# A change to a kernel

A Trainium2 kernel in raw Bass. Each change is traced through the code before it is run; then its result is given, and at the end why.

## The inputs

From the reference program:

~~~python
D_MODEL = 1024
BATCH = 1
SEQ = 2048
DEPTH = 1
DEC_BATCH = 1
DEC_SEQ = 32
PAST_LEN = 2048
CHUNK = 64
POOL_WINDOWS = (2, 4, 8, 16)
N_POOL_GROUPS = 4
POOL_GROUP_DIM = 128
POOL_WIDTH = N_POOL_GROUPS * POOL_GROUP_DIM
POOL_OUT_GROUP = D_MODEL // N_POOL_GROUPS
POOL_BUF = max(POOL_WINDOWS) - 1
N_HEADS = 8
N_KV_HEADS = 2
HEAD_DIM = 64
Q_GROUP = N_HEADS // N_KV_HEADS
ATTN_WIDTH = N_HEADS * HEAD_DIM
KV_WIDTH = N_KV_HEADS * HEAD_DIM
WINDOW = 128
WINDOW_CHUNKS = WINDOW // CHUNK
ROPE_DIM = HEAD_DIM // 4
ROPE_THETA = 500000.0
D_FF = 4 * D_MODEL
RMS_EPS = 1e-6
IN_WIDTH = POOL_WIDTH + ATTN_WIDTH + 2 * KV_WIDTH + 2 * D_MODEL
kernel_name = "hybrid_pool_swa_sink_streaming_step"
_drawn_inputs = setup_inputs
def setup_inputs(seed: int = 0) -> dict:
    key = jax.random.key(seed)
    ks = jax.random.split(key, 20)
    f32 = jnp.float32
    kv_buf = min(WINDOW, PAST_LEN)
    n = lambda k, s, sc: jax.random.normal(k, s, f32) * sc
    return {
        "x_prompt": n(ks[0], (BATCH, SEQ, D_MODEL), 1.0),
        "x_sample": n(ks[1], (DEC_BATCH, DEC_SEQ, D_MODEL), 1.0),
        "cache_k": n(ks[2], (DEPTH, DEC_BATCH, kv_buf, N_KV_HEADS, HEAD_DIM), 1.0),
        "cache_v": n(ks[3], (DEPTH, DEC_BATCH, kv_buf, N_KV_HEADS, HEAD_DIM), 1.0),
        "state_pool": n(ks[4], (DEPTH, DEC_BATCH, POOL_BUF, POOL_WIDTH), 1.0),
        "norm_mix": 1.0 + n(ks[5], (DEPTH, D_MODEL), 0.02),
        "w_in": n(ks[6], (DEPTH, D_MODEL, IN_WIDTH), D_MODEL ** -0.5),
        "sinks": n(ks[7], (DEPTH, N_HEADS), 0.5),
        "w_pool": n(ks[8], (DEPTH, N_POOL_GROUPS, POOL_GROUP_DIM, POOL_OUT_GROUP), POOL_GROUP_DIM ** -0.5),
        "pool_scale": 1.0 + n(ks[9], (DEPTH, D_MODEL), 0.02),
        "w_attn_up": n(ks[10], (DEPTH, ATTN_WIDTH, D_MODEL), ATTN_WIDTH ** -0.5),
        "w_out": n(ks[11], (DEPTH, D_MODEL, D_MODEL), D_MODEL ** -0.5),
        "norm_mlp": 1.0 + n(ks[12], (DEPTH, D_MODEL), 0.02),
        "w_up": n(ks[13], (DEPTH, D_MODEL, D_FF), D_MODEL ** -0.5),
        "w_down": n(ks[14], (DEPTH, D_FF, D_MODEL), D_FF ** -0.5),
        "norm_final": 1.0 + n(ks[15], (D_MODEL,), 0.02),
    }
def setup_inputs(seed=0):
    import zlib
    import numpy as np
    out = dict(_drawn_inputs(seed))
    spreads = {}
    factors = {'sinks': 8.0, 'pool_scale': 6.159, 'norm_mlp': 3.367, 'norm_final': 2.844}
    for name, (base, spread) in spreads.items():
        noise = np.random.default_rng([zlib.crc32(name.encode()), seed]).standard_normal(out[name].shape)
        drawn = base * np.exp(spread * noise) if base else spread * noise
        out[name] = __import__('jax').numpy.asarray(drawn.astype(out[name].dtype))
    for name, factor in factors.items():
        out[name] = (out[name] * factor).astype(out[name].dtype)
    return out
~~~

## The kernel

This version passes the check below. Parts that the changes do not touch are left out, as marked.

~~~python
from contextlib import ExitStack
import numpy as np
import concourse.bass as bass
from concourse import mybir
F32 = mybir.dt.float32
F32R = mybir.dt.float32r
ALU = mybir.AluOpType
ACT = mybir.ActivationFunctionType
AX = mybir.AxisListType.X
P = 128
D = 1024
KD = D // P
SEQ, DEC = 2048, 32
TB = 512
NB = SEQ // TB
CH = 64
NC = TB // CH
NT = TB // P
HD = 64
NJ = 4
# ... lines 21 to 25 left out
DFF = 4096
NQ = DFF // D
WIDTH = P * KD
CMAX = TB + DEC
# ... lines 30 to 32 left out
EPS = 1e-6
SCALE = HD ** -0.5
# ... lines 35 to 42 stand in the diff
UNITS = M_MLP + 2 * KD * NQ
AO_WIDTH = (NJ + 1) * P
RAW = 4
K_HALF = TB // 2 + CH
ROT = HD // 4
PARTNERS = [(p + ROT // 2) % ROT if p < ROT else p for p in range(32)]
# ... lines 49 to 55 stand in the diff
PHASES = 2 * NQ
ORDER = [(0, 1), (0, 5), (1, 1), (1, 5), (0, 2), (1, 2), (0, 6), (0, 3), (1, 6), (1, 3), (0, 7), (1, 7), (2, 5), (0, 4),
         (2, 2), (1, 4), (2, 1), (3, 5), (3, 1), (3, 2), (2, 6), (2, 3), (3, 6), (3, 3), (2, 7), (3, 7), (2, 4), (3, 4)]
NT7 = len(ORDER)
TOKENS = PHASES * NT7
RING = 8
QUAD = {1: 0, 5: 1, 3: 2, 7: 3, 6: 4, 2: 5, 4: 6}
SUM = {5: 0, 6: 1, 7: 2, 3: 3}
SPLIT_PHASES = (0, 2, 4, 6, 7)
WIN = [("qkv", 0), ("qkv", 2), ("qkv", 4), ("xp", 0), ("xp", 2)] + [("gp", m) for m in (0, 2, 4, 6)] + [
    ("ga", m) for m in (0, 2, 4, 6)]
NPAIR = len(WIN)
GATES = NPAIR - 4
# ... lines 69 to 75 left out
        at = 7 * (GATES + m // 2) + 9.2 + 2 * (m % 2)
# ... lines 77 to 81 left out
MTOK = [tok for _, tok in mixer_tokens()]
NM = len(MTOK)
TT = NM + TOKENS
def place_of(key):
    return next(i for i, at in enumerate(KEYS) if at >= key)
ATT_AT = [place_of(31 + 4 * n) for n in range(NC + 2)]
# ... lines 88 to 103 stand in the diff
          y0, y123, k_new, v_new, p_new, k_old_out, v_old_out, ks_new, vs_new, ps_new):
    with ExitStack() as ctx:
        def sem(name):
            return ctx.enter_context(nc.semaphore(name))
        class Signal:
            def __init__(self, name, items):
                self.sem = sem(name)
                self.count = {item: n + 1 for n, item in enumerate(items)}
        def cols(b):
            return CMAX if b == 0 else TB
# ... lines 114 to 120 left out
        def place(name, shape, at, dt=F32):
# ... lines 122 to 126 left out
        hT = own("hT", [P, KD, CMAX])
# ... lines 128 to 130 left out
        rms, acc = own("rms", [P, CMAX]), own("acc", [P, CMAX])
# ... lines 132 to 158 left out
        wring = place("wring", [P, RING, 2, QW], at_w, F32R)
# ... lines 160 to 164 left out
        work = place("work", [P, 5, CMAX], at_z)
# ... lines 166 to 178 left out
        def mix_set(p):
            return x_set if p % 2 else mid_set if p < GATES else att_set
        n_split = len(SPLIT_PHASES) * PAIRS
        sums_d = nc.dram_tensor("weight_sums", [PHASES * PAIRS, P, 4, QW], F32, kind="Internal").ap()
        split_d = nc.dram_tensor("weight_split", [n_split, P, 3, 2, QW], F32, kind="Internal").ap()
        mix_sums_d = nc.dram_tensor("mix_sums", [NPAIR, P, QW], F32, kind="Internal").ap()
        mix_split_d = nc.dram_tensor("mix_split", [NPAIR, P, 3, 2, QW], F32, kind="Internal").ap()
# ... lines 186 to 192 left out
        g_mix, p_scale, g_mlp, g_fin = (vec[:, i * KD:(i + 1) * KD] for i in range(4))
        eps = eps_tile[:, :]
        smax, negm, sinkd, esink, rsum, den, rden = (columns[:, i, :] for i in range(7))
        prod = [ctx.enter_context(nc.psum_tensor(f"prod{i}", [P, 2, 512], F32)) for i in range(2)]
        auxA = ctx.enter_context(nc.psum_tensor("auxA", [P, 2, 512], F32))
        auxB = ctx.enter_context(nc.psum_tensor("auxB", [P, 2, 512], F32))
        def pview(t, b):
            return t[:, 0:2, 0:CMAX // 2] if b == 0 else t[:, 0:1, 0:TB]
        def sview(ap, b):
            return ap[:, 0:cols(b)].rearrange("p (s n) -> p s n", s=2 if b == 0 else 1)
        def f(ap):
            return ap.bitcast(F32)
# ... lines 205 to 243 left out
        ring_in = [sem(f"ring_in{i}") for i in range(RING)]
        set_out = [sem(f"set_out{i}") for i in range(2)]
        mix_out = [sem(f"mix_out{i}") for i in range(2)]
# ... lines 247 to 250 left out
        down_added = sem("down_added")
# ... lines 252 to 257 left out
        def tile_at(kind, b, k):
            if kind == "x" or (kind, b) == ("h", 0):
                return k
            return ORD[k] if kind == "h" or b == 0 else FK[k]
        s_sq = Signal("squared", [(*n, k) for n in norms for k in range(KD)])
# ... lines 263 to 270 left out
        s_fg = Signal("final_gained", [(b, tile_at("f", b, k)) for b in blocks[:-1] for k in range(KD)])
# ... lines 272 to 295 left out
        s_gz = Signal("gate_scaled", [(0, kind, m) for kind in ("gp", "ga") for m in range(KD)])
# ... lines 297 to 302 left out
        s_mH = Signal("merged_high", tiles)
        s_mL = Signal("merged_low", tiles)
        s_h = Signal("h_added", [(b, m) for b in blocks for m in (range(KD) if b == 0 else ORD)])
        pairs = [(p,) for p in range(PHASES * PAIRS)]
        split_pairs = [(p,) for (p,) in pairs if p // PAIRS in SPLIT_PHASES]
        s_S = Signal("weights_summed", pairs)
# ... lines 309 to 315 stand in the diff
        gain_pairs = [(*n, j) for n in gained for j in range(PAIRS)]
        s_xr = Signal("x_normed", [(b, m) for b in later for m in ORD])
        s_g = Signal("gained", [(*n, m) for n in gained for m in ORD])
# ... lines 319 to 335 left out
        s_add = Signal("down_product_added", [(b, q, j, r) for b in later for q in range(NQ) for j, r in ORDER if r != 2])
        def wait(eng, signal, *item):
            eng.wait_ge(signal.sem, signal.count[item])
# ... lines 339 to 342 left out
        raw_at, raw_count, raw_free = {}, {}, {}
        at, landed, holder = 0, [0] * (2 * RAW), {}
        for item in splits:
            width = 1 if item[0] == "tok" else 2
            slot = at % (2 * RAW)
# ... lines 348 to 354 left out
        for b in later:
            for i in range(TT):
                if presplit(i):
                    landed[((b - 1) * TT + i) % RING] += 16
                    ring_count[b, i] = landed[((b - 1) * TT + i) % RING]
        set_count, landed = {}, [0, 0]
        for p in range(PHASES * PAIRS):
# ... lines 362 to 368 stand in the diff
                found += [(b + 1, i) for i in range(max(lo - TT, 0), hi - TT) if not presplit(i)]
# ... lines 370 to 372 left out
        def ring_slot(b, i):
            return ((b - 1) * TT + i) % RING
        def wait_split_low(eng, *item):
            eng.wait_ge(w_low, split_no[item])
        def wait_raw(eng, *item):
            eng.wait_ge(raw_in[raw_at[item]], raw_count[item])
# ... lines 379 to 388 left out
        def wait_place(eng, b, i):
            eng.wait_ge(prod_done, UNITS + (b - 1) * TT + i + 1)
        def wait_token(eng, b, t):
            wait_place(eng, b, NM + t)
        def hid(q, i):
            return 8 * q + i + 1
        def inverse(kind, b):
            return acc if kind == "f" or (kind == "x" and b > 0) else rms
        def squares_bank(kind, b):
            return (kind == "h" and b > 0) or (kind == "x" and b > 1) or (kind == "f" and b > 0)
        def squares(kind, b, k):
            if (kind, b) == ("x", 0):
                return hT[:, k, :]
# ... lines 402 to 407 stand in the diff
            def raw_place_free(*item):
                for before in raw_free[item]:
                    wait_split_low(sp, *before)
                    if before[0] == "plain":
                        wait(sp, s_S, before[2] // 2)
                    if before[0] == "mix" and MIXER[before[2]][0] in ("qkv", "xp", "gp", "ga"):
                        wait(sp, s_MS, WIN.index((MIXER[before[2]][0], MIXER[before[2]][1] // 2 * 2)))
            def load_mixer_unit(i):
                raw_place_free("mix", 0, i)
                w, slot = unit_width(i), raw_at["mix", 0, i]
                sp.dma_start(raw[:, slot // 2, 0:w], weights[i, :, 0:w]).then_inc(raw_in[slot], 16)
            def load_plain_unit(n):
                raw_place_free("plain", 0, n)
                slot = raw_at["plain", 0, n]
                sp.dma_start(raw[:, slot // 2, :], weights[plain_row(n), :, :]).then_inc(raw_in[slot], 16)
            def quarter(row, half):
                return weights[row, :, half * QW:(half + 1) * QW]
            def raw_source(i):
                if i >= NM:
                    ph, k = divmod(i - NM, NT7)
                    j, r = ORDER[k]
                    if r in (1, 2, 4):
                        return quarter(mlp_row(ph // 2, ph % 2, j + PAIRS if r == 4 else j), r != 1)
                    return sums_d[ph * PAIRS + j, :, SUM[r], :]
# ... lines 432 to 438 stand in the diff
                return weights[row, :, NJ * P:AO_WIDTH] if tok[0] == "pool" else weights[row, :, 0:NJ * P]
            def load_raw_token(b, i):
                raw_place_free("tok", b, i)
# ... lines 442 to 456 stand in the diff
                sp.dma_start(xT[:, k, :], x0[:, k, :]).then_inc(x_first[k], 16)
            load_mixer_unit(1)
            sp.dma_start(cst[:, :], consts).then_inc(const_in, 16)
            load_mixer_unit(2)
            sp.dma_start(rope_0[:, :, 0:TB], tables[:, :, 0:TB]).then_inc(rope_in, 16)
            sp.dma_start(rope_0[:, :, TB:CMAX], tables[:, :, SEQ:SEQ + DEC]).then_inc(rope_in, 16)
# ... lines 463 to 479 left out
            for b in later:
                for i in range(-RING if b == 1 else 0, TT):
                    if (b, i) == (1, -RING):
                        for p in (NPAIR - 2, NPAIR - 1):
                            sp.wait_ge(mix_out[p % 2], mix_count(p))
                    if (b, i) == (1, 4 - RING):
                        sp.wait_ge(set_out[0], set_count[PHASES * PAIRS - 2])
                    for at in raw_tokens(b, ahead - (b - 1) * TT, i + 14):
                        load_raw_token(*at)
# ... lines 489 to 504 stand in the diff
                    t = i - NM
                    if b + 1 < NB and 0 <= t < NT7 and t % 3 == 2 and t // 3 < KD:
                        k = t // 3
                        if k == 0:
                            wait(sp, s_h, b, KD - 1)
                        sp.dma_start(xT[:, k, 0:TB], x123[b, :, k, :]).then_inc(x_in, 16)
            sp.wait_ge(copy_out, 32)
        @block.tensor
        def _(pe):
# ... lines 514 to 711 left out
            def mixer(b):
                for i, tok in enumerate(MTOK):
# ... lines 714 to 717 left out
                    if tok[0] == "att":
# ... lines 719 to 725 stand in the diff
                    if i in ATT_AT:
                        attention(b, ATT_AT.index(i))
            def plain_up(q):
                for i in range(KD):
                    if i >= 2:
                        pe.wait_ge(relu_done, hid(q, i - 2))
# ... lines 732 to 742 left out
            def plain_down(q):
                for i in range(KD):
                    if i >= 2:
                        pe.wait_ge(down_added, hid(q, i - 2))
                    else:
                        pe.wait_ge(relu_done, hid(q, KD - 2 + i))
                    wait_split_low(pe, "plain", 0, 16 * q + KD + i)
                    wslot = wm[:, i % 2]
                    for n, k in enumerate(ORD):
                        if i == 0:
# ... lines 753 to 759 stand in the diff
                j, r = ORDER[k]
                i = NM + ph * NT7 + k
# ... lines 762 to 834 left out
        def _(act):
            def copy(out, in_, scale=1.0):
                return nc.scalar.activation(out, in_, ACT.Copy, scale=scale)
            def split_high(i):
                wait_raw(act, "mix", 0, i)
                w = unit_width(i)
                copy(wm[:, i % 2, 0, 0:w], raw[:, raw_at["mix", 0, i] // 2, 0:w]).then_inc(w_high, 1)
            def split_high_plain(n):
                wait_raw(act, "plain", 0, n)
                copy(wm[:, n % 2, 0, :], raw[:, raw_at["plain", 0, n] // 2, :]).then_inc(w_high, 1)
            def split_high_token(b, i):
# ... lines 846 to 854 stand in the diff
                    if k == 0:
                        wait(act, s_sum, *norms[at - 1])
                        if kind == "f" and b + 1 < NB:
                            wait(act, s_xr, b + 1, ORD[KD - 1])
                    if k >= 2:
                        wait(act, s_acc, kind, b, k - 1)
                elif at and k >= 2:
                    wait(act, s_acc, kind, b, max(1, k - 2))
                elif at:
                    wait(act, s_acc, *norms[at - 1], KD - 1)
                nc.scalar.activation(sview(squares(kind, b, k), b if kind != "x" or b == 0 else 1),
                                     sview(src[:, tile_at(kind, b, k), :], b if kind != "x" or b == 0 else 1),
                                     ACT.Square).then_inc(s_sq.sem, 1)
# ... lines 868 to 871 left out
            def gained_high(kind, b, k):
                src, gain = (xT, g_mix) if kind == "x" else (hT, g_mlp)
# ... lines 874 to 924 left out
            def merged_high(b, m):
                if (b, m) == (0, 0):
                    act.wait_ge(mix_out[0], mix_count(GATES - 1))
                if b > 0 and m == 0:
                    wait(act, s_pL, b, G - 1)
                wait(act, s_mrg, b, m)
                copy(midH[:, m, 0:cols(b)], hT[:, m, 0:cols(b)], 0.5).then_inc(s_mH.sem, 1)
# ... lines 932 to 943 left out
            def gain(kind, b, m):
                j = m % PAIRS
                src, by = (xT, g_mix) if kind == "x" else (hT, g_mlp)
                if kind == "x":
                    wait(act, s_xr, b, m)
                    if b > 1 and m in (0, 1):
                        wait(act, s_L2, b - 1, NQ - 1, m + 2)
                elif m == 0:
                    wait(act, s_gat, b, KD - 1)
                    wait(act, s_pL, b, G - 1)
                if m < PAIRS and j >= 2:
                    wait(act, s_gL5, kind, b, j - 2)
                to = z(j, 0, 2) if m < PAIRS else z(j, 3, 7, 3)
                copy(to, halves(src[:, m, 0:TB]), by[:, m:m + 1]).then_inc(s_g.sem, 1)
            def gain_high(kind, b, m):
                j = m % PAIRS
                if m < PAIRS:
                    wait(act, T1_of[kind], kind, b, j)
                    copy(n7H[:, 0:2, j, :], z(j, 1, 3)).then_inc(s_gH2.sem, 1)
                else:
                    wait(act, T4_of[kind], kind, b, j)
                    copy(n7H[:, 2:7, j, :], z(j, 3, 8)).then_inc(s_gH5.sem, 1)
            def mix_sums_high(p):
                s_, high, _ = mix_set(p)
                wait(act, s_MS, p)
                if p >= 2:
# ... lines 970 to 976 stand in the diff
                wait(act, s_MH, p)
                act.dma_start(mix_split_d[p, :, :, 0, :], f(high[:, :, :])).then_inc(mix_out[p % 2], 16)
                wait(act, s_ML, p)
                act.dma_start(mix_split_d[p, :, :, 1, :], f(low[:, :, :])).then_inc(mix_out[p % 2], 16)
            def step_0(i):
# ... lines 982 to 989 left out
                if kind == "qkv" and m <= NJ:
                    if m == NJ:
                        wait(act, s_q, 0, 0)
                    copy(sview(work[:, Q_TILE[m % NJ], :], 0), pview(prod[i % 2], 0)).then_inc(s_tmp.sem, 1)
                if kind == "gp":
                    wait(act, s_gz, 0, "gp", m)
                    gate = hT[:, m, :]
                    nc.scalar.activation(gate, gate, ACT.Tanh, scale=0.5).then_inc(s_gp.sem, 1)
                if kind == "ga":
                    wait(act, s_gz, 0, "ga", m)
                    gate = work[:, m % 2, :]
                    nc.scalar.activation(gate, gate, ACT.Tanh, scale=0.5).then_inc(s_ga.sem, 1)
                if kind == "ao":
                    merged_high(0, m)
                if kind == "out":
                    wait(act, s_h, 0, m)
                    gained_high("h", 0, m)
                    square("h", 0, m, hT)
                if i == 6:
                    copy_v(0)
# ... lines 1010 to 1019 stand in the diff
                    store_carry(0)
            def tanh(out, in_):
                return nc.scalar.activation(out, in_, ACT.Tanh, scale=0.5)
            def win_step(b, p, r):
                kind, m = WIN[p]
                first, second = mix_tiles(p)
# ... lines 1026 to 1049 left out
            def win_gate(b, p, r):
                kind, m = WIN[p]
                if kind in ("gp", "ga"):
                    done = s_gp if kind == "gp" else s_ga
                    first, second = mix_tiles(p)
# ... lines 1055 to 1060 left out
            def mixer_step(b, i):
# ... lines 1062 to 1069 left out
                if tok[0] == "out" and tok[2]:
                    m = ORD[tok[1]]
                    wait(act, s_h, b, m)
# ... lines 1073 to 1079 stand in the diff
                if i == TRANSPOSE_AT:
                    copy_v(b)
                    if b == NB - 1:
# ... lines 1083 to 1089 left out
            def sums_high(p):
                st, split = p % 2, p // PAIRS in SPLIT_PHASES
                s_, high, _ = mlp_sets[st]
# ... lines 1093 to 1098 left out
            def sums_out(p):
                ph = p // PAIRS
# ... lines 1101 to 1135 left out
            def plain_down(q):
                for i in range(KD):
# ... lines 1138 to 1157 stand in the diff
                    wait(act, s_L2, b, q, j - 2)
                elif q > 0:
# ... lines 1160 to 1162 left out
                copy(z(j, 1, 2), bank_a(j).unsqueeze(1)).then_inc(s_z1.sem, 1)
# ... lines 1164 to 1184 left out
            def up_step(b, q, k):
# ... lines 1186 to 1237 left out
                if k == 27:
                    square_z3(b, q, 2)
                    high5(b, q, 3)
                    high2(b, q, 2)
# ... lines 1242 to 1253 stand in the diff
                    if k == 2:
                        act.wait_ge(x_in, 16 + 128 * b)
                    square("x", b + 1, k // 3, xT)
                if q < NQ - 1:
                    return
                if b + 1 < NB:
# ... lines 1260 to 1269 stand in the diff
            for k in range(KD):
                act.wait_ge(x_first[k], 16)
# ... lines 1272 to 1276 left out
            for b in blocks:
                if b == 0:
# ... lines 1279 to 1281 left out
                    sums_high(0)
                    for q in range(NQ):
# ... lines 1284 to 1289 stand in the diff
                for i in range(NM):
                    wait_place(act, b, i)
                    mixer_step(b, i)
                for q in range(NQ):
                    for k in range(NT7):
                        wait_token(act, b, 2 * q * NT7 + k)
# ... lines 1296 to 1307 left out
        def _(dve):
# ... lines 1309 to 1323 left out
            def split_low_token(b, i):
                dve.wait_ge(w_high, split_no["tok", b, i])
                slot, w = wring[:, ring_slot(b, i)], token_width(i)
# ... lines 1327 to 1330 left out
            def add_square(kind, b, k):
                wait(dve, s_sq, kind, b, k)
                n = cols(b)
                if k == 1:
                    if (kind, b) == ("f", 0):
                        wait(dve, s_xr, 1, ORD[KD - 1])
                    tt(acc[:, 0:n], squares(kind, b, 0)[:, 0:n], squares(kind, b, 1)[:, 0:n], ALU.add).then_inc(s_acc.sem, 1)
                elif k > 1:
                    wait(dve, s_acc, kind, b, k - 1)
                    tt(acc[:, 0:n], acc[:, 0:n], squares(kind, b, k)[:, 0:n], ALU.add).then_inc(s_acc.sem, 1)
            def invert(kind, b):
                r = inverse(kind, b)[:, 0:cols(b)]
# ... lines 1343 to 1349 stand in the diff
                    ins.then_inc(s_r.sem, 1)
            def gained_low(kind, b, k):
                src, gain = (xT, g_mix) if kind == "x" else (hT, g_mlp)
# ... lines 1353 to 1425 left out
            def xp_out(m):
                src, to = pview(prod[m % 2], 0), xb_0[:, m, :]
# ... lines 1428 to 1435 stand in the diff
                wait(dve, s_gp, b, m)
                h = sview(hT[:, m, :], b)
                up = pview(auxA if m % 2 else auxB, 0) if b == 0 else auxB[:, m % 2:m % 2 + 1, :]
                stt(out=h, in0=h, scalar=1.0, in1=up, op0=ALU.add, op1=ALU.mult).then_inc(s_pool.sem, 1)
            def merge(b, m):
# ... lines 1441 to 1447 stand in the diff
                stt(out=hT[:, m, 0:n], in0=hT[:, m, 0:n], scalar=p_scale[:, m:m + 1], in1=t[:, 0:n],
                    op0=ALU.mult, op1=ALU.add).then_inc(s_mrg.sem, 1)
            def merged_low(b, m):
                n = cols(b)
                wait(dve, s_mH, b, m)
                stt(out=midL[:, m, 0:n], in0=hT[:, m, 0:n], scalar=0.5, in1=f(midH[:, m, 0:n]),
                    op0=ALU.mult, op1=ALU.subtract).then_inc(s_mL.sem, 1)
# ... lines 1455 to 1460 left out
            def gain_first(kind, b, j):
                wait(dve, s_g, kind, b, j)
                tt(z(j, 2, 3), z(j, 1, 2), z(j, 0, 1), ALU.subtract).then_inc(T1_of[kind].sem, 1)
            def gain_rest(kind, b, j):
                wait(dve, s_g, kind, b, j + PAIRS)
                tt(z(j, 4, 5), z(j, 3, 4), z(j, 0, 1), ALU.subtract).then_inc(T3_of[kind].sem, 1)
                gain_second(kind, b, j)
                wait(dve, s_gT2, kind, b, j)
                tt(z(j, 7, 8), z(j, 6, 7), z(j, 5, 6), ALU.add).then_inc(T4_of[kind].sem, 1)
# ... lines 1470 to 1473 left out
            def gain_first_low(kind, b, j):
                wait(dve, T1_of[kind], kind, b, j)
                wait(dve, s_gH2, kind, b, j)
                low(n7L[:, 0:2, j, :], z(j, 1, 3), n7H[:, 0:2, j, :]).then_inc(s_gL2.sem, 1)
            def gain_rest_low(kind, b, j):
                wait(dve, T4_of[kind], kind, b, j)
                wait(dve, s_gH5, kind, b, j)
                low(n7L[:, 2:7, j, :], z(j, 3, 8), n7H[:, 2:7, j, :]).then_inc(s_gL5.sem, 1)
            def mix_sums_low(p):
                s_, high, low_ = mix_set(p)
                wait(dve, s_MH, p)
                low(low_[:, :, :], s_[:, 0:3, :], high[:, :, :]).then_inc(s_ML.sem, 1)
            def step_0(i):
# ... lines 1487 to 1490 left out
                if i == NJ + 1:
                    v = work[:, 1, :]
                    wait(dve, s_q, 0, 1)
                    tt(sview(v, 0), pview(prod[i % 2], 0), sview(rms, 0), ALU.mult).then_inc(s_vn.sem, 1)
# ... lines 1495 to 1503 stand in the diff
                    if m == 0:
                        dve.wait_ge(x_again, 16)
                    tt(sview(hT[:, m, :], 0), sview(xT[:, m, :], 0), pview(prod[i % 2], 0), ALU.add).then_inc(s_h.sem, 1)
# ... lines 1507 to 1511 left out
                else:
                    split_low_plain(i + 2 - M_MLP)
                if kind == "out":
                    gained_low("h", 0, m)
                    add_square("h", 0, m)
                if kind == "ao":
                    merged_low(0, m)
                if i == 0:
                    invert("x", 0)
                if i == 1:
                    scale_angles()
                if i in ROTATE_0:
# ... lines 1524 to 1531 stand in the diff
                    wait(dve, s_m1, b, p)
                    wait(dve, s_m0, b, p)
                    tt(first, first, prod[p % 2][:, 1, :], ALU.add).then_inc(s_m01.sem, 1)
                if r == 7:
                    wait(dve, s_m5, b, p)
                    tt(second[:, 0:HT], second[:, 0:HT], mix_a(p), ALU.add).then_inc(s_m2.sem, 1)
            def mixer_step(b, i):
# ... lines 1539 to 1557 left out
                if tok[0] == "out" and tok[2]:
# ... lines 1559 to 1564 left out
                    else:
                        gain_rest("h", b, j)
                        add_square("h", b, tok[1])
# ... lines 1568 to 1575 stand in the diff
                    norm_probs(b, ATT_AT.index(i))
            def sums_low(n):
                p = n // 2
                if n % 2 == 0 and p // PAIRS in SPLIT_PHASES:
                    wait(dve, s_SH, p)
                    s_, high, low_ = mlp_sets[p % 2]
# ... lines 1582 to 1606 left out
            def plain_down(q):
                for i in range(KD):
                    m, n = ORD[i], 16 * q + KD + i
# ... lines 1610 to 1628 stand in the diff
                tt(z(j, 0, 2), z(j, 0, 2), banks_cb(j), ALU.add).then_inc(s_t1.sem, 1)
            def relu_z01(b, q, j):
                wait(dve, s_t1, b, q, j)
                stt(out=z(j, 0, 2), in0=z(j, 0, 2), scalar=0.0, in1=halves(rms[:, 0:TB]), op0=ALU.max,
                    op1=ALU.mult).then_inc(s_y01.sem, 1)
# ... lines 1634 to 1739 left out
            def down_step(b, q, k):
# ... lines 1741 to 1746 left out
                if q == 1 and b + 1 < NB and k in (8, 12, 16, 20):
                    invert_part("x", b + 1, k // 4 - 2)
                if q < NQ - 1:
# ... lines 1750 to 1764 stand in the diff
                gained_low("x", 0, k)
# ... lines 1766 to 1795 left out
        def _(pool):
# ... lines 1797 to 1801 left out
            def sums(s_, first, second, signal):
                a11, a12 = raw[:, first, 0:QW], raw[:, first, QW:2 * QW]
                a21, a22 = raw[:, second, 0:QW], raw[:, second, QW:2 * QW]
                link(tt(s_[:, 2, :], a11, a21, ALU.subtract))
                link(tt(s_[:, 1, :], s_[:, 2, :], a22, ALU.subtract))
                tt(s_[:, 0, :], s_[:, 1, :], a11, ALU.subtract)
                tt(s_[:, 3, :], a12, s_[:, 1, :], ALU.add).then_inc(signal.sem, 1)
            def sum_weights(p):
                wait_raw(pool, "plain", 0, 2 * p)
                wait_raw(pool, "plain", 0, 2 * p + 1)
                if p >= 2:
# ... lines 1813 to 1821 stand in the diff
                    wait(pool, s_nL, "x", 0, KD - 1)
# ... lines 1823 to 1829 stand in the diff
                if b == 0:
# ... lines 1831 to 1847 left out
                src = x
# ... lines 1849 to 1911 left out
    for at in range(0, P, half):
# ... lines 1913 to 1920 left out
    def cols(at):
        return np.arange(at, at + P)
# ... lines 1923 to 1932 left out
        "ga": lambda m: tile(w_in, cols(ga0 + m * P)),
        "ao": lambda m: tile(up_rows, cols(m * P)),
# ... lines 1935 to 1938 left out
    for kind, m in MIXER:
# ... lines 1940 to 1983 left out
    first = token_major(got["y0"])
# ... lines 1985 to 1992 left out
~~~

## The check

Each version is built for the chip and then run in the instruction-level simulator with its race detector on. The run must end, and the outputs must be finite and agree with the reference within bounds. A version can fail by a data race, a semaphore race, a deadlock, NaN or inf, wrong values, a read of memory that it has not written, or a refusal by the build. The simulator fills memory that was never written with NaN and refuses most reads of bytes that still belong to an earlier tile.

## Change 1, to the kernel above

~~~diff
--- before.py
+++ after.py
@@ -35,8 +35,8 @@
 MASKED = -1e30
 ORD = [0, 4, 1, 5, 2, 6, 3, 7]
 MIXER = [("qkv", m) for m in range(6)] + [("xp", m) for m in range(G)] + [("gp", m) for m in range(KD)]
-for m in range(0, KD, 2):
-    MIXER += [("ga", m), ("ga", m + 1), ("ao", m), ("ao", m + 1)]
+for m in range(KD):
+    MIXER += [("ga", m), ("ao", m)]
 MIXER += [("out", m) for m in range(KD)]
 M_MLP = len(MIXER)
 M_OUT = M_MLP - KD
@@ -49,7 +49,7 @@
 POOLED = KD - G
 ATT0 = 8
 Q_TILE = (0, 1, 3, 4)
-ROTATE_0 = (2, 3, 5, 6, 7)
+ROTATE_0 = (1, 2, 3, 4, 6)
 HT = TB // 2
 QW = 4 * P
 PAIRS = 4
@@ -88,16 +88,21 @@
 TRANSPOSE_AT = place_of(28)
 ROTATE_AT = [place_of(key) for key in (7, 13, 15, 20, 23)]
 POOLED_AT = [place_of(key) for key in (33, 40, 49, 58)]
-Y_AT = [place_of(key) for key in (13, 17, 21, 25)]
-GAIN_AT = (6, 10, 14, 19)
+Y_AT = [place_of(key) for key in (17, 21, 25, 29)]
+GAIN_AT = (5, 10, 15, 20)
+SUMS_AT, PARTS_AT = (0, 1, 3, 5), (1, 2, 4, 6)
+FINAL_DOWN, FINAL_AT = 4, (0, 2, 4, 6)
+FINAL_SUM = 8
 CARRY_AT = place_of(72)
 RELOAD_AT = place_of(75)
 MERGED_AT = {m: MTOK.index(("att", m)) for m in range(KD)}
-SUM_UNITS = [2 * p if p < GATES else 2 * GATES + 4 * (p - GATES) for p in range(NPAIR)]
+SUM_UNITS = [(2 * p, 2 * p + 1) if p < GATES else (4 * p - 2 * GATES, 4 * p - 2 * GATES + 2) for p in range(NPAIR)]
+SUM_STEP = [second + 1 for _, second in SUM_UNITS]
+WHOLE_SUMS = (2, 3)
 FK = [0, 1, 4, 5, 2, 3, 6, 7]
 def presplit(i):
     if i < NM:
-        return MTOK[i][0] == "win" and MTOK[i][2] in (5, 6, 7)
+        return MTOK[i][0] == "win" and MTOK[i][2] in (5, 6, 7) and MTOK[i][1] not in WHOLE_SUMS
     ph, k = divmod(i - NM, NT7)
     return ph in SPLIT_PHASES and ORDER[k][1] in (5, 6, 7)
 def build(nc, x0, x123, weights, consts, vectors, tables, state_s, kcache_t, vcache, kold, vold,
@@ -309,7 +314,8 @@
         s_SH = Signal("weight_sums_high", split_pairs)
         s_SL = Signal("weight_sums_low", split_pairs)
         mix_pairs = [(p,) for p in range(NPAIR)]
-        s_MS, s_MH, s_ML = (Signal(f"mix_weights_{n}", mix_pairs) for n in ("summed", "high", "low"))
+        s_MS = Signal("mix_weights_summed", mix_pairs)
+        s_MH, s_ML = (Signal(f"mix_weights_{n}", [(p,) for (p,) in mix_pairs if p not in WHOLE_SUMS]) for n in ("high", "low"))
         gained = []
         for b in later:
             gained += [("x", b), ("h", b)]
@@ -362,7 +368,7 @@
             landed[p % 2] += 48 if p // PAIRS in SPLIT_PHASES else 16
             set_count[p] = landed[p % 2]
         def mix_count(p):
-            return 48 * (p // 2 + 1)
+            return sum(32 if n in WHOLE_SUMS else 48 for n in range(p % 2, p + 1, 2))
         def raw_tokens(b, lo, hi):
             found = [(b, i) for i in range(max(lo, 0), min(hi, TT)) if not presplit(i)]
             if hi > TT and b + 1 < NB:
@@ -402,6 +408,13 @@
             if squares_bank(kind, b):
                 return acc if k == 0 else auxA[:, 1, :]
             return (sq_f if (kind, b) == ("f", 0) else sq_0)[:, k % 2, :]
+        def split_source(i):
+            if i >= NM:
+                ph, k = divmod(i - NM, NT7)
+                j, r = ORDER[k]
+                return split_d[SPLIT_PHASES.index(ph) * PAIRS + j, :, SUM[r], :, :]
+            _, p, r = MTOK[i]
+            return mix_split_d[p, :, SUM[r], :, :]
         block = ctx.enter_context(nc.Block())
         @block.sync
         def _(sp):
@@ -432,7 +445,12 @@
                 tok = MTOK[i]
                 if tok[0] == "win":
                     row, r = MIXER.index(WIN[tok[1]]), tok[2]
-                    return mix_sums_d[tok[1], :, :] if r == 3 else quarter(row + (r == 4), r != 1)
+                    if r in (5, 6, 7):
+                        return mix_split_d[tok[1], :, SUM[r], 0, :]
+                    if r == 3:
+                        return mix_sums_d[tok[1], :, :]
+                    first, second = SUM_UNITS[tok[1]]
+                    return quarter(second if r == 4 else first, r != 1)
                 if tok[0] == "out":
                     return quarter(M_OUT + ORD[tok[1]], tok[2])
                 row = MIXER.index(("ao", tok[1]))
@@ -442,15 +460,8 @@
                 slot, w = raw_at["tok", b, i], token_width(i)
                 sp.dma_start(rawq[:, slot, 0:w], raw_source(i)).then_inc(raw_in[slot], 16)
             def load_split_token(b, i):
-                if i >= NM:
-                    ph, k = divmod(i - NM, NT7)
-                    j, r = ORDER[k]
-                    src = split_d[SPLIT_PHASES.index(ph) * PAIRS + j, :, SUM[r], :, :]
-                else:
-                    _, p, r = MTOK[i]
-                    src = mix_split_d[p, :, SUM[r], :, :]
                 slot = ring_slot(b, i)
-                sp.dma_start(f(wring[:, slot, :, :]), src).then_inc(ring_in[slot], 16)
+                sp.dma_start(f(wring[:, slot, :, :]), split_source(i)).then_inc(ring_in[slot], 16)
             sp.dma_start(vec[:, :], vectors).then_inc(vec_in, 16)
             load_mixer_unit(0)
             for k in range(KD):
@@ -489,16 +500,16 @@
                     ahead = max(ahead, (b - 1) * TT + i + 14)
                     nb, n = (b, i + RING) if i + RING < TT else (b + 1, i + RING - TT)
                     if nb < NB and presplit(n):
-                        if i >= 0:
-                            wait_place(sp, b, i)
-                        load_split_token(nb, n)
+                        if i < 0:
+                            load_split_token(nb, n)
                     if i == 0:
                         if b == 1:
                             wait_plain(sp, 2 * KD * NQ - 1)
-                            sp.wait_ge(set_out[1], set_count[PHASES * PAIRS - 1])
                         else:
-                            wait_place(sp, b - 1, TT - 1)
+                            wait_place(sp, b - 1, TT - 6)
                         sp.dma_start(rope_b[:, :, :], tables[:, :, b * TB:(b + 1) * TB]).then_inc(rope_in, 16)
+                    if (b, i) == (1, TRANSPOSE_AT):
+                        sp.wait_ge(set_out[1], set_count[PHASES * PAIRS - 1])
                     if i == RELOAD_AT:
                         wait(sp, s_pv, b, NC - 1)
                         sp.dma_start(xT[:, :, 0:TB], x123[b - 1, :, :, :]).then_inc(x_again, 16)
@@ -719,7 +730,7 @@
                         att_token(b, i, tok[1])
                     if tok[0] == "out":
                         out_token(b, i, *tok[1:])
-                    if i == 3:
+                    if i == FINAL_SUM:
                         sum_squares("f", b - 1)
                     if i == TRANSPOSE_AT:
                         transpose_v(b)
@@ -753,7 +764,7 @@
                             pe.wait_ge(hid_low, hid(q, n))
                         ins = three(prod[i % 2], 0, wslot, k * P, midH, midL, k, n == 0, n == KD - 1)
                     ins.then_inc(prod_done, 1)
-                    if (q, i) == (0, 0):
+                    if (q, i) == (0, 2):
                         sum_squares("x", 1)
             def token(b, ph, k, kps):
                 q, down = divmod(ph, 2)
@@ -846,9 +857,15 @@
                 wait_raw(act, "tok", b, i)
                 w = token_width(i)
                 copy(wring[:, ring_slot(b, i), 0, 0:w], rawq[:, raw_at["tok", b, i], 0:w]).then_inc(w_high, 1)
+            def load_split_token(b, i):
+                slot = ring_slot(b, i)
+                act.dma_start(f(wring[:, slot, :, :]), split_source(i)).then_inc(ring_in[slot], 16)
             def weights_ahead(b, i):
                 for at in raw_tokens(b, i + RING, i + RING + 1):
                     split_high_token(*at)
+                nb, n = (b, i + RING) if i + RING < TT else (b + 1, i + RING - TT)
+                if nb < NB and presplit(n):
+                    load_split_token(nb, n)
             def square(kind, b, k, src):
                 at = norms.index((kind, b))
                 if squares_bank(kind, b):
@@ -970,7 +987,10 @@
                     act.wait_ge(mix_out[p % 2], mix_count(p - 2))
                 else:
                     wait(act, s_nL, "x", 0, KD - 1)
-                copy(high[:, :, :], s_[:, 0:3, :]).then_inc(s_MH.sem, 1)
+                if p in WHOLE_SUMS:
+                    act.dma_start(mix_split_d[p, :, :, 0, :], s_[:, 0:3, :]).then_inc(mix_out[p % 2], 16)
+                else:
+                    copy(high[:, :, :], s_[:, 0:3, :]).then_inc(s_MH.sem, 1)
                 act.dma_start(mix_sums_d[p], s_[:, 3, :]).then_inc(mix_out[p % 2], 16)
             def mix_sums_out(p):
                 _, high, low = mix_set(p)
@@ -1010,10 +1030,10 @@
                 if i == 10:
                     store_kv(0)
                 attention(0, i - ATT0)
-                if i - 1 in SUM_UNITS:
-                    mix_sums_high(SUM_UNITS.index(i - 1))
-                if i - 2 in SUM_UNITS:
-                    mix_sums_out(SUM_UNITS.index(i - 2))
+                if i in SUM_STEP:
+                    mix_sums_high(SUM_STEP.index(i))
+                if i - 1 in SUM_STEP and SUM_STEP.index(i - 1) not in WHOLE_SUMS:
+                    mix_sums_out(SUM_STEP.index(i - 1))
                 if i in (8, 12, 16, 20):
                     pooled_high(0, (8, 12, 16, 20).index(i))
                 if i == 22:
@@ -1073,7 +1093,9 @@
                     gain("h", b, m)
                     square("h", b, tok[1], hT)
                     gain_high("h", b, m)
-                if i == 4:
+                if i in FINAL_AT:
+                    final_square(b - 1, FINAL_DOWN + FINAL_AT.index(i))
+                if i == FINAL_SUM + 1:
                     root("f", b - 1)
                 if i in Y_AT:
                     store_y(b - 1, Y_AT.index(i))
@@ -1138,20 +1160,17 @@
                     n = 16 * q + KD + i
                     wait_plain(act, n)
                     plain_split_ahead(n + 2)
-                    if (q, i) == (0, 1):
+                    if (q, i) == (0, 3):
                         root("x", 1)
                     if q == NQ - 1:
-                        m = ORD[i]
-                        if 3 <= i <= 6:
-                            gain_high("x", 1, i - 3)
-                            gain_high("x", 1, i + 1)
-                        if 2 <= i <= 5:
-                            gain("x", 1, i - 2)
-                            gain("x", 1, i + 2)
-                        act.wait_ge(down_added, hid(q, i))
-                        square("f", 0, i, hT)
-                        wait(act, s_sq, "f", 0, i)
-                        copy(hT[:, m, :], hT[:, m, :], g_fin[:, m:m + 1]).then_inc(s_fg.sem, 1)
+                        if i in PARTS_AT:
+                            gain_high("x", 1, PARTS_AT.index(i))
+                            gain_high("x", 1, PARTS_AT.index(i) + PAIRS)
+                        if i in SUMS_AT:
+                            gain("x", 1, SUMS_AT.index(i))
+                            gain("x", 1, SUMS_AT.index(i) + PAIRS)
+                        if 2 <= i < 2 + FINAL_DOWN:
+                            final_square(0, i - 2)
                     sums_step(n)
             def copy_p1(b, q, j):
                 if j >= 2:
@@ -1242,12 +1261,16 @@
                     square_z3(b, q, 3)
                     high2(b, q, 3)
             def final_square(b, n):
-                m = FK[n]
-                wait(act, s_add, b, NQ - 1, m % PAIRS, 3 if m < PAIRS else 4)
+                m = tile_at("f", b, n)
+                if b == 0:
+                    act.wait_ge(down_added, hid(NQ - 1, n))
+                else:
+                    wait(act, s_add, b, NQ - 1, m % PAIRS, 3 if m < PAIRS else 4)
                 square("f", b, n, hT)
                 if b + 1 < NB:
                     wait(act, s_sq, "f", b, n)
-                    copy(hT[:, m, 0:TB], hT[:, m, 0:TB], g_fin[:, m:m + 1]).then_inc(s_fg.sem, 1)
+                    h = hT[:, m, 0:cols(b)]
+                    copy(h, h, g_fin[:, m:m + 1]).then_inc(s_fg.sem, 1)
             def down_step(b, q, k):
                 weights_ahead(b, NM + (2 * q + 1) * NT7 + k)
                 if q == 0 and b + 1 < NB and k % 3 == 2 and k // 3 < KD:
@@ -1260,10 +1283,10 @@
                     for j, at in enumerate(GAIN_AT):
                         if k in (at, at + 1):
                             gain("x", b + 1, j + PAIRS * (k - at))
-                        if k in (at + 1, at + 2):
-                            gain_high("x", b + 1, j + PAIRS * (k - at - 1))
+                        if k in (at + 2, at + 3):
+                            gain_high("x", b + 1, j + PAIRS * (k - at - 2))
                 for n, at in enumerate((8, 10, 14, 16, 22, 24, 27, 27)):
-                    if k == at:
+                    if k == at and (n < FINAL_DOWN or b + 1 == NB):
                         final_square(b, n)
             split_high(0)
             act.wait_ge(vec_in, 16)
@@ -1284,6 +1307,8 @@
                         plain_up(q)
                         plain_down(q)
                     act.wait_ge(set_out[0], set_count[PHASES * PAIRS - 2])
+                    for p in (NPAIR - 2, NPAIR - 1):
+                        act.wait_ge(mix_out[p % 2], mix_count(p))
                     for at in raw_tokens(1, 4, RING):
                         split_high_token(*at)
                     continue
@@ -1343,7 +1368,7 @@
                 wait(dve, s_root, kind, b)
                 nc.vector.reciprocal(r, r).then_inc(s_r.sem, 1)
             def invert_part(kind, b, part):
-                r = inverse(kind, b)[:, part * P:(part + 1) * P]
+                r = inverse(kind, b)[:, part * P:cols(b) if part == NT - 1 and kind == "f" else (part + 1) * P]
                 wait(dve, s_root, kind, b)
                 ins = nc.vector.reciprocal(r, r)
                 if part == NT - 1:
@@ -1428,8 +1453,8 @@
                 tt(to[:, 16:16 + 272], src[:, 0, :], rms[:, 0:272], ALU.mult)
                 tt(to[:, 16 + 272:XW], src[:, 1, 0:240], rms[:, 272:TB], ALU.mult)
                 tt(to[:, XWMAX - DEC:XWMAX], src[:, 1, 240:272], rms[:, TB:CMAX], ALU.mult).then_inc(s_xb.sem, 1)
-            def scale_gate(m, to):
-                tt(sview(to, 0), pview(prod[m % 2], 0), sview(rms, 0), ALU.mult).then_inc(s_gz.sem, 1)
+            def scale_gate(bank, to):
+                tt(sview(to, 0), pview(bank, 0), sview(rms, 0), ALU.mult).then_inc(s_gz.sem, 1)
             def gate_pool(b, m):
                 if b == 0:
                     wait(dve, s_pp, b, m)
@@ -1441,7 +1466,7 @@
                 n = cols(b)
                 wait(dve, s_ga, b, m)
                 t = work[:, m % 2, :] if b == 0 else gate_tile(m)
-                up = pview(prod[m % 2], 0) if b == 0 else auxA[:, m % 2:m % 2 + 1, :]
+                up = pview(prod[1], 0) if b == 0 else auxA[:, m % 2:m % 2 + 1, :]
                 stt(out=sview(t, b), in0=sview(t, b), scalar=1.0, in1=up, op0=ALU.add, op1=ALU.mult).then_inc(s_gat.sem, 1)
                 wait(dve, s_gat, b, m)
                 wait(dve, s_pool, b, m)
@@ -1495,9 +1520,9 @@
                 if kind == "xp":
                     xp_out(m)
                 if kind == "gp":
-                    scale_gate(m, hT[:, m, :])
+                    scale_gate(prod[i % 2], hT[:, m, :])
                 if kind == "ga":
-                    scale_gate(m, work[:, m % 2, :])
+                    scale_gate(prod[i % 2], work[:, m % 2, :])
                 if kind == "ao":
                     merge(0, m)
                 if kind == "out":
@@ -1524,8 +1549,8 @@
                     rotate(0, ROTATE_0.index(i))
                 if 0 <= i - ATT0 < nchunks(0):
                     norm_probs(0, i - ATT0)
-                if i - 1 in SUM_UNITS:
-                    mix_sums_low(SUM_UNITS.index(i - 1))
+                if i in SUM_STEP and SUM_STEP.index(i) not in WHOLE_SUMS:
+                    mix_sums_low(SUM_STEP.index(i))
             def win_step(b, p, r):
                 first, second = mix_tiles(p)
                 if r == 3:
@@ -1568,8 +1593,10 @@
                         gain_rest_low("h", b, j)
                 if tok[0] == "att":
                     merged_low(b, tok[1])
-                if i == 4:
-                    invert("f", b - 1)
+                if i in FINAL_AT:
+                    add_square("f", b - 1, FINAL_DOWN + FINAL_AT.index(i))
+                if FINAL_SUM < i <= FINAL_SUM + NT:
+                    invert_part("f", b - 1, i - FINAL_SUM - 1)
                 if i in ROTATE_AT:
                     rotate(b, ROTATE_AT.index(i))
                 if i in ATT_AT and ATT_AT.index(i) < NC:
@@ -1610,19 +1637,17 @@
                     wait_plain(dve, n)
                     tt(sview(hT[:, m, :], 0), sview(hT[:, m, :], 0), pview(prod[i % 2], 0), ALU.add).then_inc(down_added, 1)
                     plain_split_ahead(n + 2)
-                    if (q, i) == (0, 2):
+                    if (q, i) == (0, 4):
                         invert("x", 1)
                     if q == NQ - 1:
-                        if 3 <= i <= 6:
-                            gain_first_low("x", 1, i - 3)
-                            gain_rest_low("x", 1, i - 3)
-                        if 2 <= i <= 5:
-                            gain_first("x", 1, i - 2)
-                            gain_rest("x", 1, i - 2)
-                        if i >= 2:
-                            add_square("f", 0, i - 1)
-                        if i == KD - 1:
-                            add_square("f", 0, i)
+                        if i in PARTS_AT:
+                            gain_first_low("x", 1, PARTS_AT.index(i))
+                            gain_rest_low("x", 1, PARTS_AT.index(i))
+                        if i in SUMS_AT:
+                            gain_first("x", 1, SUMS_AT.index(i))
+                            gain_rest("x", 1, SUMS_AT.index(i))
+                        if 4 <= i < 3 + FINAL_DOWN:
+                            add_square("f", 0, i - 3)
                     sums_low(n)
             def add_cb(b, q, j):
                 wait(dve, s_z0, b, q, j)
@@ -1750,15 +1775,16 @@
                     return
                 if b + 1 < NB:
                     for j, at in enumerate(GAIN_AT):
-                        if k == at:
+                        if k == at + 1:
                             gain_first("x", b + 1, j)
-                        if k == at + 1:
+                        if k == at + 2:
                             gain_rest("x", b + 1, j)
+                        if k == at + 3:
                             gain_first_low("x", b + 1, j)
-                        if k == at + 2:
+                        if k == at + 4:
                             gain_rest_low("x", b + 1, j)
                 for n, at in ((1, 11), (2, 15), (3, 17), (4, 23), (5, 25), (6, 27), (7, 27)):
-                    if k == at:
+                    if k == at and (n < FINAL_DOWN or b + 1 == NB):
                         add_square("f", b, n)
             split_low(0)
             for k in range(KD):
@@ -1813,9 +1839,9 @@
                     pool.wait_ge(set_out[p % 2], set_count[p - 2])
                 sums(mlp_sets[p % 2][0], raw_at["plain", 0, 2 * p] // 2, raw_at["plain", 0, 2 * p + 1] // 2, s_S)
             def sum_mix_weights(p):
-                u = SUM_UNITS[p]
-                wait_raw(pool, "mix", 0, u)
-                wait_raw(pool, "mix", 0, u + 1)
+                first, second = SUM_UNITS[p]
+                wait_raw(pool, "mix", 0, first)
+                wait_raw(pool, "mix", 0, second)
                 if p >= 2:
                     pool.wait_ge(mix_out[p % 2], mix_count(p - 2))
                 elif p == 1:
@@ -1823,7 +1849,7 @@
                     wait(pool, s_sq, "x", 0, KD - 1)
                 if p >= GATES and p % 2 == 0:
                     wait(pool, s_pv, 0, NC)
-                sums(mix_set(p)[0], raw_at["mix", 0, u] // 2, raw_at["mix", 0, u + 1] // 2, s_MS)
+                sums(mix_set(p)[0], raw_at["mix", 0, first] // 2, raw_at["mix", 0, second] // 2, s_MS)
             def pooling(b, g):
                 w = XWMAX if b == 0 else XW
                 x, diff, sq = by_block(b, xb_0, xb_b)[:, g, :], by_block(b, diff_0, diff_b), by_block(b, sq_0, sq_b)
~~~

### Trace

1. The hunks in order.
 - MIXER now interleaves `ga m`, `ao m` per m; ROTATE_0 moves.
 - Y_AT, GAIN_AT, SUMS_AT, PARTS_AT, FINAL_* and FINAL_SUM are retimed. SUM_UNITS becomes pairs, SUM_STEP and WHOLE_SUMS are new, and presplit excludes pairs 2 and 3.
 - s_MH and s_ML lose pairs 2 and 3; mix_count weighs them 32.
 - split_source is shared, and raw_source reads mix_split_d[..., 0, :] for the whole sums.
 - Split-token loads move from SP to ACT for i >= 0; the rope and set_out waits on SP move.
 - PE sum_squares moves to FINAL_SUM and (0, 2).
 - ACT mix_sums_high sends s_ directly for whole pairs; step_0 triggers use SUM_STEP.
 - The final norm is divided between plain_down or down_step and the next mixer.
 - ACT gains mix_out waits before block 1.
 - DVE invert_part covers "f"; scale_gate takes a bank; merge reads prod[1]; gain steps move.
 - Pool sum_mix_weights reads the pairs of SUM_UNITS.

2. Unit numbers. qkv gives 6, xp gives G = 4 (WIN holds xp 0 and 2), and gp gives 8, so `ga 0` is unit 18, `ao 0` is 19, `ga 1` is 20 and `ao 7` is 33; out runs 34 to 41. WIN has 3 + 2 + 4 + 4 = 13 entries, so NPAIR = 13 and GATES = 9. SUM_UNITS: p = 0 gives (0, 1), p = 8 gives (16, 17), p = 9 gives (18, 20), p = 12 gives (30, 32). These are ga 0/1 and ga 6/7, as WIN wants. SUM_STEP = 2, 4, ..., 18, 21, 25, 29, 33.

3. Do the banks follow the new order? ga m sits at 18 + 2m, which is even, hence prod[0]; `scale_gate(prod[i % 2], ...)` reads that. ao m sits at 19 + 2m, which is odd; `pview(prod[1], 0)` reads that. work[:, m % 2] is rewritten by ga 2 at unit 22, after merge(0, 0) at unit 19; between them DVE waits in merged_low(0, 0) for s_mH, which ACT raises only after its wait for merge's s_mrg. s_gz items are gp 0..7 then ga 0..7, and the order of increments is unchanged. The PE side waits of these units are left out, and nothing is guessed about them.

4. Can the raw ring starve on pairs two units apart? It holds 4 units. Unit 22 takes the place of 18 and waits for s_MS(9), which needs 18 and 20; 20 is loaded before 22. Unit 24 takes the place of 20 and needs the same sum; then p = 10 has 22 and 24. No cycle arises from the ring alone.

5. Counts for the whole pairs. For p = 2, ACT issues mix_split_d (+16) and mix_sums_d (+16), 32 in all, and mix_sums_out is skipped, which agrees with the 32 in mix_count. Pool at p = 4 waits for mix_count(2) = 48 + 32 = 80 before it overwrites s_, so both DMAs have finished with it; a full multiple of 16 per DMA is the only sign that the data landed, as the Trainium skill's DMA page states. The low half of mix_split_d for pairs 2 and 3 is never written, but presplit excludes them and raw_source reads index 0 only.

6. Where does ACT now wait on these counts? merged_high holds: `if (b, m) == (0, 0): act.wait_ge(mix_out[0], mix_count(GATES - 1))`. GATES - 1 = 8, and mix_count(8) sums n = 0, 2, 4, 6, 8: 48 + 32 + 48 + 48 + 48 = 224. The wait protects mid_set, which mix_set(8) uses, before midH is overwritten.

7. At which step does ACT issue the DMAs that carry mix_out[0] to 224? Pair 8 has SUM_STEP 18. At i = 18, `if i in SUM_STEP: mix_sums_high(...)` copies high and issues mix_sums_d[8], +16. The other two, high and low to mix_split_d[8], come from mix_sums_out(8), called under `if i - 1 in SUM_STEP`, so at i = 19.

8. At which step does ACT call merged_high(0, 0)? The printed step_0 has `if kind == "ao": merged_high(0, m)`, and MIXER[19] = ("ao", 0), so it is also i = 19. Within step_0 this line stands before `if kind == "out"`, `if i == 6`, `if i == 10`, attention and the SUM_STEP lines. ACT therefore reaches the wait for 224 first and issues mix_sums_out(8) only afterwards.

9. Could another increment reach 224? Before that wait mix_out[0] has received p = 0: 48, p = 2: 32, p = 4: 48, p = 6: 48, and the mix_sums_d part of p = 8: 16. The sum is 192. The printed increments of mix_out are all `act.dma_start` in mix_sums_high and mix_sums_out, on this same queue. The next even pair, p = 10, comes at step 25, also behind the wait. The Trainium skill's DMA page says that semaphore waits of a DMA happen on the issuing sequencer, so a DMA later in ACT's program is not dispatched past a blocked one.

10. Is step_0's kind really MIXER[i]? The line giving it is left out, but in the same function `m <= NJ` reads prod[i % 2] under kind "qkv", and DVE handles v at i = NJ + 1 = 5, the sixth qkv unit; this is the indexing by i. In the old code ao 0 was unit 20, high ran at 17 and out at 18, so the wait came two steps after its DMAs. The new order brings ao 0 to 19 and moves the out of pair 8 to 19, and the order within a step decides.

11. Remaining places briefly. load_split_token moved to ACT runs in weights_ahead, after the step's place wait, so the ring slot being replaced has been consumed. SP's raw loads for block 1 have their own mix_out waits, and ACT gains waits for both last pairs before its loads. invert_part for "f" runs 4 parts at 9 to 12, cols(b) = 512 for later blocks and 544 for block 0, so the last part reaches 544. final_square at 0, 2, 4, 6 precedes the PE sum at 8. None of these comes before block 0's unit 19.

12. Weighing. The ACT queue stops in block 0 at unit 19, waiting for 224 with 192 as the most that can arrive; the missing 32 are issued by ACT itself later. DVE then waits on s_mH, and PE on further weight splits from ACT, so everything stalls. It holds on every schedule. The forecast is a deadlock.

Verdict before the run: it deadlocks (chance of passing: 3 in 100).

### Result

The version deadlocked.

~~~text
DeadlockException: Deadlock detected!
simulate(): machine quiescent with 8 timeline(s) still parked — deadlock:
  Core 0: ACT waits for an instruction of its own.
  Core 0: ACT is stuck at I-22638 (EventSemaphore, just before kernel.py:848): mix_out0 (Sem141) is 192 and must be >= 224. ACT I-22641 (DMACopy, kernel.py:998) would add 16, but comes 2 instructions after this wait, on the same engine; 7 more instructions would add to it.
  Core 0: PE is stuck at I-3415 (EventSemaphore, just before kernel.py:527): w_low (Sem122) is 22 and must be >= 23. DVE I-28238 (TensorTensor, kernel.py:1341) would add 1, but comes 2 instructions after I-28234, where DVE is stuck; 845 more instructions would add to it.
  Core 0: PL is stuck at I-34416 (EventSemaphore, just before kernel.py:1831): mix_out0 (Sem141) is 192 and must be >= 224. ACT I-22641 (DMACopy, kernel.py:998) would add 16, but comes 2 instructions after I-22638, where ACT is stuck; 7 more instructions would add to it.
  Core 0: SP is stuck at I-246 (EventSemaphore, just before kernel.py:431): w_low (Sem122) is 22 and must be >= 23. DVE I-28238 (TensorTensor, kernel.py:1341) would add 1, but comes 2 instructions after I-28234, where DVE is stuck; 845 more instructions would add to it.
  Core 0: DVE is stuck at I-28234 (TensorScalarPtr, kernel.py:1478): merged_high (Sem189) is 0 and must be >= 1. ACT I-22639 (Activation, kernel.py:848) would add 1, but comes 1 instruction after I-22638, where ACT is stuck; 31 more instructions would add to it.
~~~

## Trying a fix

Steps 6 to 9 of the trace found this fault. ACT's own wait in `merged_high(0, 0)` is the message's `mix_out0 ... is 192 and must be >= 224`; the 16 two instructions behind it belongs to `mix_sums_out(8)`, in the same unit 19.

~~~diff
--- before.py
+++ after.py
@@ -1020,4 +1020,6 @@
                     gate = work[:, m % 2, :]
                     nc.scalar.activation(gate, gate, ACT.Tanh, scale=0.5).then_inc(s_ga.sem, 1)
+                if kind in ("ao", "out") and i - 1 in SUM_STEP:
+                    mix_sums_out(SUM_STEP.index(i - 1))
                 if kind == "ao":
                     merged_high(0, m)
@@ -1033,5 +1035,5 @@
                 if i in SUM_STEP:
                     mix_sums_high(SUM_STEP.index(i))
-                if i - 1 in SUM_STEP and SUM_STEP.index(i - 1) not in WHOLE_SUMS:
+                if kind not in ("ao", "out") and i - 1 in SUM_STEP and SUM_STEP.index(i - 1) not in WHOLE_SUMS:
                     mix_sums_out(SUM_STEP.index(i - 1))
                 if i in (8, 12, 16, 20):
~~~

At unit 19 both DMAs of pair 8 now precede the wait, and 192 + 32 = 224. Their own wait needs `mix_sums_low(8)`, which DVE runs at unit 18. Pair 12 likewise goes out at the head of unit 34, before `gained_high`; its low half is made at unit 33. The other pairs keep their place. The risk is a second fault after unit 19, in retimed norm steps or left-out waits, which the first run never reached. A pass is somewhat more likely. Chance of passing: 66 in 100.

The patched version passed the check.

The run confirms that both transfers of pair 8 now precede the wait; the patched version was not run on a chip. The patch cures the fault by program order and gives up no line of the change. "Their own wait needs `mix_sums_low(8)`" holds for the low transfer; the high one waits for s_MH. Moving pair 12's call at unit 34 was not tested alone, so its need is unproven.

## Why change 1 failed

The deciding rule is ACT's program order, read from the code: an engine that waits for increments it issues itself must issue them above the wait. Before the change the call for pair 8 ran at step 18 and `ao 0` was unit 20, so step order protected the same wait. The skill's DMA page puts a DMA's semaphore waits on the issuing sequencer, so a chip would hang as well (not run).

The trace in hindsight. The trace reached the real cause; steps 6 to 9 decided it. Step 12 is false in "PE on further weight splits from ACT": PE waits for w_low, which a DVE instruction would raise, behind DVE's stop on merged_high. Step 10 inferred the left-out line that sets kind, and the result bears it out. Step 11 rested on the unprinted call of `weights_ahead` in mixer_step, and on its argument, when it said the ring slot "has been consumed" (the place wait ahead of mixer_step is printed); the first run stopped in block 0 and did not settle that, but the patched version keeps those lines and passed. The trace named no second fault, and the passing run showed none.

To carry over. When a reordered schedule moves a consumer step on an engine that also issues the DMAs it waits for, recount at which step and at which line within the step each needed increment is issued, and check that the wait comes after the last of them.
